# A change to a kernel

A Trainium2 kernel in Tile. Each change is traced through the code before it is run; then its result is given, and at the end why.

## The inputs

From the reference program:

~~~python
D_MODEL = 1024
BATCH = 1
SEQ = 256
DEPTH = 2
D_MIX = D_MODEL
D_ATTN = D_MIX // 2
D_POOL = D_MIX - D_ATTN
N_HEADS = 8
HEAD_DIM = D_ATTN // N_HEADS
ROT_DIM = HEAD_DIM // 4
ROPE_THETA = 500000.0
MOBA_BLOCK = 256
MOBA_TOPK = 3
Q_CHUNK = 32
POOL_WINDOWS = (2, 4, 8, 16)
N_POOL_GROUPS = len(POOL_WINDOWS)
POOL_GROUP = D_POOL // N_POOL_GROUPS
D_IN = 3 * D_ATTN + D_POOL
N_EXPERTS = 16
N_EXPERT_GROUPS = 4
EXPERTS_PER_GROUP = N_EXPERTS // N_EXPERT_GROUPS
TOP_K = 2
D_EXPERT = 512
DEEPNORM_ALPHA = (2 * DEPTH) ** 0.25
DEEPNORM_BETA = (8 * DEPTH) ** -0.25
N_MOD = 6
LN_EPS = 1e-5
NEG_INF = -1e30
kernel_name = "hymba_moba_pool_grouped_moe_deepnorm"
_drawn_inputs = setup_inputs
def setup_inputs(seed: int = 0) -> dict:
    key = jax.random.key(seed)
    ks = jax.random.split(key, 20)
    f32 = jnp.float32
    nrm = lambda k, shape, s: jax.random.normal(k, shape, f32) * s
    x = jax.random.normal(ks[0], (BATCH, SEQ, D_MODEL), f32)
    c = jax.random.normal(ks[1], (BATCH, D_MODEL), f32)
    w_mod = nrm(ks[2], (DEPTH, D_MODEL, N_MOD * D_MODEL), 0.5 * D_MODEL ** -0.5)
    b_mod = nrm(ks[3], (DEPTH, N_MOD * D_MODEL), 0.02)
    w_in = nrm(ks[4], (DEPTH, D_MODEL, D_IN), D_MODEL ** -0.5)
    col_scale = jnp.concatenate([jnp.ones((2 * D_ATTN,), f32),
                                 jnp.full((D_ATTN,), DEEPNORM_BETA, f32),
                                 jnp.ones((D_POOL,), f32)])
    w_in = w_in * col_scale
    w_pool = nrm(ks[5], (DEPTH, N_POOL_GROUPS, POOL_GROUP, POOL_GROUP), POOL_GROUP ** -0.5 * DEEPNORM_BETA)
    pool_scale = 1.0 + nrm(ks[6], (DEPTH, D_POOL), 0.1)
    w_out = nrm(ks[7], (DEPTH, D_MIX, D_MODEL), D_MIX ** -0.5 * DEEPNORM_BETA)
    ln1_g = 1.0 + nrm(ks[8], (DEPTH, D_MODEL), 0.05)
    ln1_b = nrm(ks[9], (DEPTH, D_MODEL), 0.02)
    w_router = nrm(ks[10], (D_MODEL, N_EXPERTS), D_MODEL ** -0.5)
    router_bias = nrm(ks[11], (N_EXPERTS,), 0.01)
    w_gate = nrm(ks[12], (DEPTH, N_EXPERTS, D_MODEL, D_EXPERT), D_MODEL ** -0.5)
    w_up = nrm(ks[13], (DEPTH, N_EXPERTS, D_MODEL, D_EXPERT), D_MODEL ** -0.5)
    w_down = nrm(ks[14], (DEPTH, N_EXPERTS, D_EXPERT, D_MODEL), D_EXPERT ** -0.5 * DEEPNORM_BETA)
    ln2_g = 1.0 + nrm(ks[15], (DEPTH, D_MODEL), 0.05)
    ln2_b = nrm(ks[16], (DEPTH, D_MODEL), 0.02)
    return {"x": x, "c": c, "w_mod": w_mod, "b_mod": b_mod, "w_in": w_in,
            "w_pool": w_pool, "pool_scale": pool_scale, "w_out": w_out,
            "ln1_g": ln1_g, "ln1_b": ln1_b, "w_router": w_router,
            "router_bias": router_bias, "w_gate": w_gate, "w_up": w_up,
            "w_down": w_down, "ln2_g": ln2_g, "ln2_b": ln2_b}
def setup_inputs(seed=0):
    import zlib
    import numpy as np
    out = dict(_drawn_inputs(seed))
    spreads = {}
    factors = {'b_mod': 3.182, 'pool_scale': 6.646}
    for name, (base, spread) in spreads.items():
        noise = np.random.default_rng([zlib.crc32(name.encode()), seed]).standard_normal(out[name].shape)
        drawn = base * np.exp(spread * noise) if base else spread * noise
        out[name] = __import__('jax').numpy.asarray(drawn.astype(out[name].dtype))
    for name, factor in factors.items():
        out[name] = (out[name] * factor).astype(out[name].dtype)
    return out
~~~

## The kernel

This version passes the check below. Parts that the changes do not touch are left out, as marked.

~~~python
import math
from contextlib import ExitStack
import concourse.bass as bass
import concourse.tile as tile
from concourse import mybir
from concourse._compat import with_exitstack
F = mybir.dt.float32
BF = mybir.dt.bfloat16
FR = mybir.dt.float32r
I32 = mybir.dt.int32
AF = mybir.ActivationFunctionType
OP = mybir.AluOpType
AX = mybir.AxisListType
D = 1024
S = 256
DEPTH = 2
NH = 8
DH = 64
NE = 16
DE = 512
CAP = 64
NPAIR = NE // 2
WINDOWS = (2, 4, 8, 16)
ALPHA = (2 * DEPTH) ** 0.25
EPS = 1e-5
NEG = -1e30
NS = 21
SCRATCH = 2048
OFF = 1000.0
class Stream:
    def __init__(self, nc, pool, limit):
        self.nc, self.pool, self.limit = nc, pool, limit
        self.items, self.tiles = [], {}
        self.issued = 0
        self.live = 0
    def add(self, key, src):
        self.items.append((key, src))
    def pump(self):
        while self.issued < len(self.items) and self.live < self.limit:
            key, src = self.items[self.issued]
            self.issued += 1
            if callable(src):
                src()
                continue
            t = self.pool.tile([128, 2048], F, name="wr")
            v = t[:, 0:src.shape[1] * src.shape[2]].rearrange("p (a b) -> p a b", a=src.shape[1])
            self.nc.sync.dma_start(v, src)
            self.tiles[key] = v
            self.live += 1
    def allow(self, limit):
        self.limit = limit
        self.pump()
    def get(self, key):
        return self.tiles[key]
    def free(self, key):
        del self.tiles[key]
        self.live -= 1
        self.pump()
@with_exitstack
def tile_trunk(ctx, tc, x, c, w_mod, b_mod, w_in, w_pool, pool_scale, w_out, ln1_g, ln1_b,
               w_router, router_bias, w_gate, w_up, w_down, ln2_g, ln2_b, rope_t, out):
    nc = tc.nc
    V, A, P, T = nc.vector, nc.scalar, nc.gpsimd, nc.tensor
    const = ctx.enter_context(tc.tile_pool(name="const", bufs=1))
    ring = ctx.enter_context(tc.tile_pool(name="ring", bufs=NS))
    big = ctx.enter_context(tc.tile_pool(name="big", bufs=1))
    s2p = ctx.enter_context(tc.tile_pool(name="s2p", bufs=5))
    s1p = ctx.enter_context(tc.tile_pool(name="s1p", bufs=3))
    tiny = ctx.enter_context(tc.tile_pool(name="tiny", bufs=2))
    psp = ctx.enter_context(tc.tile_pool(name="psp", bufs=8, space=bass.MemoryType.PSUM))
    ctx.enter_context(tc.manual_schedule())
    def ps():
        return psp.tile([128, 512], F, name="ps")
    def slot(dt=F):
        return ring.tile([128, 2048], dt, name="wr")
    def s2(n=512):
        return s2p.tile([128, 512], F, name="s2")[:, :n]
    st = Stream(nc, ring, 1)
    def add_mod(l, v):
        for q in range(4):
            st.add(("m", l, v, q), w_mod[l].rearrange("(p k) n -> p k n", k=8)
                   [:, 2 * q:2 * q + 2, v * D:(v + 1) * D])
    def add_in(l):
        w = w_in[l].rearrange("(k p) n -> p k n", p=128)
        for q in range(4):
            st.add(("in", l, "qk", q), w[:, 2 * q:2 * q + 2, 0:D])
        for i, nm in ((3, "p"), (2, "v")):
            for q in range(2):
                st.add(("in", l, nm, q), w[:, 4 * q:4 * q + 4, i * 512:(i + 1) * 512])
    def add_out(l):
        for q in (2, 3, 0, 1):
            st.add(("out", l, q), w_out[l].rearrange("(k p) n -> p k n", p=128)[:, 2 * q:2 * q + 2, :])
    def pieces(nm, i):
        last = i == NPAIR - 1
        if nm == "d":
            return [(0, 2, 0), (2, 4, 0), (0, 2, 1), (2, 3, 1), (3, 4, 1)] if last else [(0, 4, 0), (0, 4, 1)]
        return [(0, 4, 0), (4, 6, 0), (6, 8, 0)] if last and nm == "u" else [(0, 4, 0), (4, 8, 0)]
    def add_pair(l, i):
        for nm, w in (("g", w_gate), ("u", w_up), ("d", w_down)):
            for q, (k0, k1, n) in enumerate(pieces(nm, i)):
                for e in (2 * i, 2 * i + 1):
                    st.add((nm, l, e, q), w[l, e].rearrange("(p k) n -> p k n", p=128)[:, k0:k1, n * 512:(n + 1) * 512])
    xt = big.tile([128, 2, D], F, name="xt")
    wps = {}
    def load_wp(l):
        wps[l] = const.tile([128, 4, 128], F, name="wp", bufs=1)
        nc.sync.dma_start(wps[l], w_pool[l].rearrange("g c e -> c g e"))
    add_mod(0, 1)
    st.add("x", lambda: nc.sync.dma_start(xt, x[0].rearrange("(t p) d -> p t d", p=128)))
    add_mod(0, 0)
    for l in range(DEPTH):
        add_in(l)
        st.add(("wp", l), lambda l=l: load_wp(l))
        for v in (2, 4, 3):
            add_mod(l, v)
        add_out(l)
        add_mod(l, 5)
        if l + 1 < DEPTH:
            add_mod(l + 1, 1)
        for i in range(NPAIR):
            add_pair(l, i)
        if l + 1 < DEPTH:
            add_mod(l + 1, 0)
    cc = const.tile([128, 8], F, name="cc")
    st.pump()
    nc.sync.dma_start(cc, c.rearrange("a (p k) -> (a p) k", k=8))
    st.allow(5)
    condT = const.tile([128, 8, 32], F, name="condT")
    P.memset(condT, 0.0)
    th = tiny.tile([128, 8], F, name="th")
    A.activation(th, cc, AF.Tanh, scale=0.5)
    V.tensor_scalar(th, th, 0.5, 0.5, op0=OP.mult, op1=OP.add)
    V.tensor_mul(condT[:, :, 0], th, cc)
    NV = DEPTH * 6
    first = slot()
    brow, zt = first[:, 0:D], first[:, D:D + 512]
    A.dma_start(brow[0:NV], b_mod.rearrange("l (v d) -> (l v) d", d=D))
    norms = (ln1_g, ln1_b, ln2_g, ln2_b)
    P.memset(zt[0:32], 0.0)
    for j, a in enumerate(norms):
        A.dma_start(zt[4 * j:4 * j + 4], a.rearrange("l (n d) -> (l n) d", n=2))
    for j, v in enumerate((2, 5)):
        A.dma_start(zt[16 + 4 * j:20 + 4 * j], b_mod[:, v * D:(v + 1) * D].rearrange("l (n d) -> l n d", n=2))
    psrow = s2(128)[0:8]
    A.dma_start(psrow, pool_scale.rearrange("l (g p) -> (l g) p", p=128))
    cs = const.tile([128, 2, 16], F, name="cs")
    A.dma_start(cs, rope_t)
    wr = const.tile([128, 8, 32], F, name="wr_")
    P.memset(wr, 0.0)
    A.dma_start(wr[:, :, 0:NE], w_router.rearrange("(p k) e -> p k e", k=8))
    rb = const.tile([128, NE], F, name="rb")
    A.dma_start(rb, bass.AP(tensor=router_bias.tensor, offset=router_bias.offset, ap=[[0, 128], [1, NE]]))
    st.allow(NS - 1)
    jp = s2p.tile([128, 128], I32, name="s2")
    P.iota(jp, pattern=[[1, 128]], base=0, channel_multiplier=-1)
    ident = const.tile([128, 128], F, name="ident")
    V.tensor_scalar(ident, jp, 0.0, None, op0=OP.is_equal)
    mhalf = const.tile([128, 1], F, name="mhalf")
    V.memset(mhalf, -0.5)
    mask = const.tile([128, 128], F, name="mask")
    V.tensor_scalar(mask, jp, 0.0, NEG, op0=OP.is_gt, op1=OP.mult)
    tri = const.tile([128, 128], BF, name="tri")
    V.tensor_scalar(tri, jp, 0.0, None, op0=OP.is_gt)
    ones = const.tile([128, 128], BF, name="ones")
    V.memset(ones, 1.0)
    onesf = const.tile([128, 1], F, name="onesf")
    V.memset(onesf, 1.0)
    slots = const.tile([128, 128], F, name="slots")
    P.iota(slots, pattern=[[1, 128]], base=-int(OFF), channel_multiplier=0, allow_small_or_imprecise_dtypes=True)
    selm = const.tile([128, 2], F, name="selm")
    V.tensor_add(selm, ident[:, 0:64:32], ident[:, 64:128:32])
    sel16 = const.tile([128, 32], F, name="sel16")
    V.reduce_sum(sel16, ident.rearrange("p (j e) -> p e j", e=32), axis=AX.X)
    before = const.tile([128, 4, 4], F, name="before")
    V.memset(before, 0.0)
    for i in range(1, 4):
        V.memset(before[:, i, 0:i], 1.0)
    firstw = const.tile([128, 4], F, name="firstw")
    for g in range(4):
        V.memset(firstw[:, g:g + 1], 4.0 - g)
    rcnt = const.tile([128, 4, 16], F, name="rcnt")
    P.iota(rcnt, pattern=[[0, 4], [1, 16]], base=1, channel_multiplier=0, allow_small_or_imprecise_dtypes=True)
    for g, w in enumerate(WINDOWS):
        V.tensor_scalar(rcnt[:, g], rcnt[:, g], float(w), None, op0=OP.min)
    V.reciprocal(rcnt, rcnt)
    pscol = const.tile([128, 8], F, name="pscol")
    bcol = const.tile([128, 2, 8, 16], F, name="bcol")
    rowz = const.tile([128, 512], BF, name="rowz")
    selz = const.tile([128, 32], BF, name="selz")
    def bias_cols():
        t_ = ps()
        T.transpose(t_[:, 0:8], psrow, ident[0:8, 0:8])
        A.copy(pscol, t_[:, 0:8])
        b = ps()
        bv = b[:, 0:256].rearrange("p (m k r) -> p m k r", m=2, k=8)
        for k in range(8):
            T.transpose(bv[:, 0, k, 0:NV], brow[0:NV, k * 128:(k + 1) * 128], ident[0:NV, 0:NV])
            T.transpose(bv[:, 1, k, 0:NV], brow[0:NV, k::8], ident[0:NV, 0:NV])
        A.copy(bcol[:, :, :, 0:NV], bv[:, :, :, 0:NV])
    def row_parts():
        z = ps()
        id3 = s2(96)
        V.tensor_copy(id3[0:32].rearrange("p (g r) -> p g r", g=3), ident[0:32, None, 0:32].to_broadcast([32, 3, 32]))
        T.matmul(z[0:96], id3[0:32], zt[0:32], start=True, stop=True)
        zr, zb = s2(), s2p.tile([128, 512], BF, name="s2")
        P.memset(rowz, 0.0)
# ... lines 207 to 212 left out
        V.tensor_copy(rowz[64:96], zr[64:96])
        V.tensor_add(selz, ident[:, 0:32], ident[:, 32:64])
        V.tensor_add(selz, selz, ident[:, 64:96])
    colt = {}
    gb = {}
    macc = {}
    def mod_mm(l, v):
        acc = ps()
        for q in range(4):
            w = st.get(("m", l, v, q))
            for kk in range(2):
                for n in range(2):
                    j = 2 * kk + n
                    T.matmul(acc[32 * j:32 * j + 32, :], condT[:, 2 * q + kk, :], w[:, kk, n * 512:(n + 1) * 512],
                             start=(q == 0), stop=(q == 3))
            st.free(("m", l, v, q))
        macc[l, v] = acc
    def mod_fin(l, v):
        acc = macc.pop((l, v))
        part = s2()
        A.copy(part, acc)
        if v == 5:
            return lambda: spread(l, v, [(selm[:, n:n + 1], part) for n in range(2)])
        b = ps()
        for k in range(4):
            T.transpose(b[:, k * 128:(k + 1) * 128], part[:, k * 128:(k + 1) * 128], ident)
        col = const.tile([128, 8], F, name=f"col{v}", bufs=2)
        V.reduce_sum(col.rearrange("p (n k) -> p n k", n=2),
                     b.rearrange("p (k o n r) -> p n k o r", k=4, o=2, n=2)[:, :, :, :, 0], axis=AX.X)
        V.scalar_tensor_tensor(col, col, 1.0 if v == 1 else 0.0, bcol[:, 0, :, 6 * l + v], op0=OP.add, op1=OP.add)
        colt[l, v] = col
    def spread(l, v, parts):
        t = big.tile([128, D], F, name="gb")
        for n, (sel, src) in enumerate(parts):
            b = ps()
            r = 16 + 4 * (2, 5).index(v) + 2 * l + n
            T.matmul(b, sel.to_broadcast([128, 128]), src, start=True, stop=False)
            T.matmul(b, selz[:, r:r + 1].to_broadcast([128, 128]), rowz, start=False, stop=True)
            A.copy(t[:, n * 512:(n + 1) * 512], b)
        gb[l, v] = t
    def mod_dve(l, v, acc):
        for q in range(4):
            w = st.get(("m", l, v, q))
            for kk in range(2):
                k = 2 * q + kk
                if k == 0:
                    V.tensor_scalar(acc, w[:, kk], condT[:, k, 0:1], None, op0=OP.mult)
                else:
                    V.scalar_tensor_tensor(acc, w[:, kk], condT[:, k, 0:1], acc, op0=OP.mult, op1=OP.add)
            st.free(("m", l, v, q))
    def mod_dve_fin(l, v, acc):
        if v == 2:
            spread(l, v, [(onesf, acc[:, n * 512:(n + 1) * 512]) for n in range(2)])
            return
        col = const.tile([128, 8], F, name=f"col{v}", bufs=2)
        for h in range(2):
            b = ps()
            for k in range(4):
                T.transpose(b[:, k * 128:(k + 1) * 128], acc[:, 4 * h + k::8], ident)
            V.reduce_sum(col[:, 4 * h:4 * h + 4], b.rearrange("p (k r) -> p k r", k=4), axis=AX.X)
        V.scalar_tensor_tensor(col, col, 1.0 if v == 4 else 0.0, bcol[:, 1, :, 6 * l + v], op0=OP.add, op1=OP.add)
        colt[l, v] = col
    def stats(src):
        b = tiny.tile([128, 2, 6], F, name="bn")
        for h in range(2):
            V.bn_stats(b[:, h, :], src[:, h * 512:(h + 1) * 512])
        return stats_end(b)
    def stats_end(b):
        mv = tiny.tile([128, 2], F, name="mv")
        V.bn_aggr(mv, b)
        rs = tiny.tile([128, 1], F, name="rs")
        V.tensor_scalar_add(rs, mv[:, 1:2], EPS)
        P.tensor_tensor(rs, rs, mhalf, op=OP.pow)
        return mv, rs
    def plain(dst, src):
        mv, rs = stats(src)
        V.tensor_scalar(dst, src, mv[:, 0:1], rs, op0=OP.subtract, op1=OP.mult)
    def affine(dst, src, tmp, G, B, st_=None):
        mv, rs = st_ or stats(src)
        V.scalar_tensor_tensor(tmp, src, mv[:, 0:1], G, op0=OP.subtract, op1=OP.mult)
        V.scalar_tensor_tensor(dst, tmp, rs, B, op0=OP.mult, op1=OP.add)
    def norm_rows(l, j):
        w = slot()
        ts = [w[:, 0:D], w[:, D:2 * D]]
        for i, t in enumerate(ts):
            for n in range(2):
                r = 4 * (j + i) + 2 * l + n
                b = ps()
                T.matmul(b, selz[:, r:r + 1].to_broadcast([128, 128]), rowz, start=True, stop=True)
                A.copy(t[:, n * 512:(n + 1) * 512], b)
        return ts
# ... lines 304 to 316 left out
    def mixer(l, hT, xn, ready):
        pq = [[ps(), ps()] for _ in range(2)]
        def qk_mm(t):
            for q in range(4):
                w = st.get(("in", l, "qk", q))
                for kk in range(2):
                    for n in range(2):
                        k = 2 * q + kk
                        T.matmul(pq[t][n], hT[:, k, t * 128:(t + 1) * 128], w[:, kk, n * 512:(n + 1) * 512],
                                 start=(k == 0), stop=(k == 7))
                if t:
                    st.free(("in", l, "qk", q))
# ... lines 329 to 332 left out
        qk = big.tile([128, 2, D], F, name="xn")
# ... lines 334 to 339 left out
        acc = {2: acc2[:, 0:D], 4: acc2[:, D:2 * D]}
# ... lines 341 to 346 left out
        def fin_shift():
            mod_dve_fin(l, 2, acc[2])
            mod_dve_fin(l, 4, acc[4])
            acc[3] = slot()[:, 0:D]
# ... lines 351 to 361 left out
        SB = zw[:, 1088:1904].rearrange("p (g s) -> p g s", g=3)
        SA = slot()[:, 0:1088].rearrange("p (g s) -> p g s", g=4)
# ... lines 364 to 394 left out
        nm = tiny.tile([128, 3, 8], F, name="nm", bufs=1)
        sm = tiny.tile([128, 3, 8], F, name="sm", bufs=1)
        def softmax(i, Pt, bk, n, nh):
            for o in range(2):
                v = bk[o].rearrange("p (c s) -> p c s", c=nh)
                V.tensor_add(v[:, :, n - 128:n], v[:, :, n - 128:n], mask[:, None, :].to_broadcast([128, nh, 128]))
                V.tensor_reduce(nm[:, i, o:2 * nh:2], v, axis=AX.X, op=OP.max, negate=True)
                for c_ in range(nh):
                    j = 2 * c_ + o
                    A.activation(Pt[:, c_, o], v[:, c_], AF.Exp, bias=nm[:, i, j:j + 1], accum_out=sm[:, i, j:j + 1])
        def normal(i, Pt, n, nh):
            V.reciprocal(sm[:, i, 0:2 * nh], sm[:, i, 0:2 * nh])
            V.tensor_mul(Pt, Pt, sm[:, i, 0:2 * nh].rearrange("p (c o) -> p c o", o=2)[:, :, :, None]
                         .to_broadcast([128, nh, 2, n]))
# ... lines 409 to 431 left out
        catT = big.tile([128, 8, S], F, name="hT")
# ... lines 433 to 443 left out
        G, B = norm_rows(l, 0)
# ... lines 445 to 448 left out
        py = [[ps(), ps()] for _ in range(2)]
        def out_mm(t):
            for n in range(2):
                for q in (2, 3, 0, 1):
                    w = st.get(("out", l, q))
                    for kk in range(2):
                        k = 2 * q + kk
                        T.matmul(py[t][n], catT[:, k, t * 128:(t + 1) * 128], w[:, kk, n * 512:(n + 1) * 512],
                                 start=(q == 2 and kk == 0), stop=(q == 1 and kk == 1))
                    if t == 1 and n == 1:
                        st.free(("out", l, q))
        sc2, g1 = colt[l, 4], gb[l, 2]
        wrp = const.tile([128, 8, 32], F, name="wrp", bufs=1)
        P.tensor_mul(wrp, wr, sc2[:, :, None].to_broadcast([128, 8, 32]))
        def norms_of(t):
            z = xn2[t]
            bn = tiny.tile([128, 2, 6], F, name="bn")
            for n in range(2):
                c0 = slice(n * 512, (n + 1) * 512)
                V.tensor_mul(z[:, c0], py[t][n], g1[:, c0])
                V.scalar_tensor_tensor(z[:, c0], xt[:, t, c0], ALPHA, z[:, c0], op0=OP.mult, op1=OP.add)
                V.bn_stats(bn[:, n, :], z[:, c0])
            affine(xt[:, t], z, z, G, B, stats_end(bn))
            plain(z, xt[:, t])
        def turn(t):
            for h in range(2):
                b = ps()
                for k in range(4):
                    T.transpose(b[:, k * 128:(k + 1) * 128], xn2[t][:, 4 * h + k::8], ident)
                A.copy(xnT[:, 4 * h:4 * h + 4, t * 128:(t + 1) * 128], b.rearrange("p (k s) -> p k s", k=4))
# ... lines 479 to 501 left out
        sh2 = colt[l, 3]
# ... lines 503 to 507 left out
        rbias = const.tile([128, 1], F, name="rbias", bufs=1)
        A.copy(rbias, bb[:, 0:1])
        rpart = s2(S)
        def logits(t):
            bl = ps()
            for k in range(8):
                j = k % 4
                T.matmul(bl[32 * j:32 * j + 32, 0:128], wrp[:, k, :], xnT[:, k, t * 128:(t + 1) * 128],
                         start=(k < 4), stop=(k >= 4))
            A.activation(rpart[:, t * 128:(t + 1) * 128], bl[:, 0:128], AF.Identity, bias=rbias)
        xh = big.tile([128, 2, D], FR, name="hT")
        xl = big.tile([128, 2, D], FR, name="xn")
        def split(t):
            P.tensor_sub(xl[:, t], xn2[t], xh[:, t].bitcast(F))
# ... lines 522 to 563 left out
    def pool_out(l, res, catT):
        wp = wps[l]
        for g2 in range(2):
            b = ps()
            for i in range(2):
                g = 2 * g2 + i
                T.matmul(b[:, i * 256:(i + 1) * 256], wp[:, g, :], res[g], start=True, stop=True)
            for i in range(2):
                g = 2 * g2 + i
                A.activation(catT[:, 4 + g, :], b[:, i * 256:(i + 1) * 256], AF.Identity,
                             scale=pscol[:, 4 * l + g:4 * l + g + 1])
    def router(l, lg, xh, xn2, split, gate):
        def tn(shape, name, dt=F):
            return tiny.tile([128] + shape, dt, name=name, bufs=1)
# ... lines 578 to 594 left out
        V.tensor_tensor(gt, sj, si, op=OP.is_gt)
        V.tensor_tensor(eq, sj, si, op=OP.is_equal)
# ... lines 597 to 599 left out
        V.reduce_sum(rk, gt, axis=AX.X)
        tp = tn([8, 4], "r_tp")
        V.scalar_tensor_tensor(tp, rk, 1.5, se, op0=OP.is_lt, op1=OP.mult)
# ... lines 603 to 605 left out
        V.reduce_max(gm, gs, axis=AX.X)
# ... lines 607 to 609 left out
        V.reduce_max(gm, fg, axis=AX.X)
        V.tensor_tensor(fg, fg, gm[:, :, None].to_broadcast([128, 2, 4]), op=OP.is_equal)
        M = tn([2, 16], "r_M", BF)
        V.scalar_tensor_tensor(M.rearrange("p t (g e) -> p (t g) e", g=4), rk, 1.5,
                               fg.rearrange("p t g -> p (t g)")[:, :, None].to_broadcast([128, 8, 4]),
                               op0=OP.is_lt, op1=OP.mult)
        pb = ps()
        pos = pb[:, 0:32].rearrange("p (t e) -> p t e", t=2)
        T.matmul(pos[:, 0], tri, M[:, 0], start=True, stop=True)
        T.matmul(pos[:, 1], ones, M[:, 0], start=True, stop=False)
        T.matmul(pos[:, 1], tri, M[:, 1], start=False, stop=True)
        pc = ps()
        T.matmul(pc[:, 0:16], ones, M[:, 0], start=True, stop=False)
        T.matmul(pc[:, 0:16], ones, M[:, 1], start=False, stop=True)
        posm = tn([2, 16], "r_posm")
        V.scalar_tensor_tensor(posm, M, -OFF, pos, op0=OP.mult, op1=OP.add)
        def rest():
            gates = tn([2, 16], "r_gates")
            V.tensor_mul(gates, ex, M)
            V.reduce_sum(mx, gates, axis=AX.X)
            V.reciprocal(mx, mx)
            V.tensor_scalar(mx, mx, 0.5, None, op0=OP.mult)
            V.tensor_mul(gates, gates, mx[:, :, None].to_broadcast([128, 2, 16]))
            cnt = tiny.tile([128, 17], I32, name="r_cnt", bufs=1)
            V.tensor_copy(cnt[:, 0:16], pc[:, 0:16])
            V.reduce_max(cnt[:, 16:17], pc[:, 0:16], axis=AX.X)
            return gates, cnt
        return posm, rest
    def experts(l, xh, xl, posm, rest):
        sc2, sh2 = colt[l, 4], colt[l, 3]
        XE, GC, STt, GU, ACT, AT, O = {}, {}, {}, {}, {}, {}, {}
        SX, SG = {}, {}
        def onehot(i):
            e0 = 2 * i
            Sx = s2p.tile([128, 2, 4, 64], FR, name="s2")
            for t in range(2):
                V.tensor_tensor(Sx[:, t], slots[:, None, 0:64].to_broadcast([128, 4, 64]),
                                posm[:, t, e0:e0 + 4, None].to_broadcast([128, 4, 64]), op=OP.is_equal)
            SX[i] = Sx
        def gated(i):
            Sg = s2().rearrange("p (t e s) -> p t e s", t=2, e=4)
            V.tensor_mul(Sg, SX[i].bitcast(F), gates[:, :, 2 * i:2 * i + 4, None].to_broadcast([128, 2, 4, 64]))
            SG[i] = Sg
        def gather(i):
            Sx = SX[i]
            xe = slot().rearrange("p (k s) -> p k s", k=8)
            for h in range(4):
                b = ps()
                for k in range(2):
                    n = 0
                    for t in range(2):
                        for xs in (xh, xl):
                            T.matmul(b[:, k * 256:(k + 1) * 256], xs[:, t, 2 * h + k::8],
                                     Sx[:, t].rearrange("p e s -> p (e s)"), start=(n == 0), stop=(n == 3))
                            n += 1
                for k in range(2):
                    kk = 2 * h + k
                    o = xe[:, kk]
                    if h % 2:
                        V.tensor_scalar(o, b[:, k * 256:(k + 1) * 256], sc2[:, kk:kk + 1], sh2[:, kk:kk + 1],
                                        op0=OP.mult, op1=OP.add)
                    else:
                        A.activation(o, b[:, k * 256:(k + 1) * 256], AF.Identity, scale=sc2[:, kk:kk + 1],
                                     bias=sh2[:, kk:kk + 1])
            XE[i] = XE[i + 1] = xe
        def scatter(i):
            for j in range(2):
                b = ps()
                for t in range(2):
                    T.transpose(b[:, t * 128:(t + 1) * 128], SG[i][:, t, 2 * j:2 * j + 2].rearrange("p e s -> p (e s)"), ident)
                so = s1p.tile([128, S], FR, name="sT", bufs=3)
                V.tensor_scalar(so, b[:, 0:S], 0.0, None, op0=OP.is_gt)
                gc = tiny.tile([128, 1], F, name="gc", bufs=3)
                V.reduce_sum(gc, b[:, 0:S], axis=AX.X)
                STt[i + j], GC[i + j] = so, gc
        def gate_up(i):
            bs = {}
            for nm in ("g", "u"):
                bs[nm] = ps()
                for q, (k0, k1, _) in enumerate(pieces(nm, i)):
                    for k in range(k0, k1):
                        for j in range(2):
                            c0 = 128 * (i % 2) + 64 * j
                            T.matmul(bs[nm][64 * j:64 * j + 64, :], XE[i][:, k, c0:c0 + 64],
                                     st.get((nm, l, 2 * i + j, q))[:, k - k0, :], start=(k == 0), stop=(k == 7))
                    for j in range(2):
                        st.free((nm, l, 2 * i + j, q))
                if i == NPAIR - 1 and nm == "g":
                    for t in range(2):
                        for n in range(2):
                            combine_mm(i - 1, t, n, XB[t][n], False, False)
            GU[i] = bs
        def silu(i):
            bs = GU.pop(i)
            th = s2()
            A.activation(th, bs["g"], AF.Tanh, scale=0.5)
            V.scalar_tensor_tensor(th, th, 1.0, bs["g"], op0=OP.add, op1=OP.mult)
            a = s2()
            V.tensor_mul(a, th, bs["u"])
            ACT[i] = a
        def act_t(i):
            b = ps()
            for k in range(4):
                T.transpose(b[:, k * 128:(k + 1) * 128], ACT[i][:, k::4], ident)
            a = s2().rearrange("p (k s) -> p k s", k=4)
            A.copy(a, b.rearrange("p (k s) -> p k s", k=4))
            AT[i] = a
        def down(i):
            last = i == NPAIR - 1
            w = slot(FR)
            O[i] = oh, ol = w[:, 0:D], w[:, D:2 * D]
            bo = [ps(), ps()]
            for q, (k0, k1, n) in enumerate(pieces("d", i)):
                for k in range(k0, k1):
                    for j in range(2):
                        T.matmul(bo[n][64 * j:64 * j + 64, :], AT[i][:, k, 64 * j:64 * j + 64],
                                 st.get(("d", l, 2 * i + j, q))[:, k - k0, :], start=(k == 0), stop=(k == 3))
                for j in range(2):
                    st.free(("d", l, 2 * i + j, q))
                if k1 < 4:
                    continue
                o = s2()
                c0 = slice(n * 512, (n + 1) * 512)
                V.scalar_tensor_tensor(o, bo[n], GC[i], g2[:, c0], op0=OP.mult, op1=OP.mult)
                if last and n:
                    break
                A.copy(oh[:, c0], o)
                V.tensor_sub(ol[:, c0], o, oh[:, c0].bitcast(F))
            if last:
                for t in range(2):
                    combine_mm(i, t, 0, XB[t][0], False)
                    V.bn_stats(bn[t][:, 0, :], XB[t][0])
                for t in range(2):
                    T.matmul(XB[t][1], STt[i][:, t * 128:(t + 1) * 128].bitcast(F), o, start=False, stop=True)
                    V.bn_stats(bn[t][:, 1, :], XB[t][1])
        def combine_mm(i, t, n, b, start=True, stop=True):
            for j, o in enumerate(O[i]):
                T.matmul(b, STt[i][:, t * 128:(t + 1) * 128], o[:, n * 512:(n + 1) * 512],
                         start=(start and j == 0), stop=(stop and j == 1))
        def combine(i, ts=(0, 1)):
            for t in ts:
                for n in range(2):
                    c0 = slice(n * 512, (n + 1) * 512)
                    b = ps()
                    combine_mm(i, t, n, b)
                    V.tensor_add(xt[:, t, c0], xt[:, t, c0], b)
        bn = [tiny.tile([128, 2, 6], F, name="bnx") for _ in range(2)]
        def over(e, base, n, w0, w1, xo):
            pe = tiny.tile([128, 2], F, name="o_pe", bufs=1)
            V.tensor_scalar(pe, posm[:, :, e], -float(base), None, op0=OP.add)
            Sx = s2p.tile([128, 2, 128], FR, name="s2")
            V.tensor_tensor(Sx[:, :, 0:n], slots[:, None, 0:n].to_broadcast([128, 2, n]),
                            pe[:, :, None].to_broadcast([128, 2, n]), op=OP.is_equal)
            Sg = s2(256).rearrange("p (t s) -> p t s", t=2)
            V.tensor_mul(Sg[:, :, 0:n], Sx[:, :, 0:n].bitcast(F), gates[:, :, e, None].to_broadcast([128, 2, n]))
            xe = xo.rearrange("p (k s) -> p k s", k=8)
            for h in range(2):
                b = ps()
                for k in range(4):
                    m = 0
                    for t in range(2):
                        for xs in (xh, xl):
                            T.matmul(b[:, k * 128:k * 128 + n], xs[:, t, 4 * h + k::8], Sx[:, t, 0:n],
                                     start=(m == 0), stop=(m == 3))
                            m += 1
                for k in range(4):
                    kk = 4 * h + k
                    V.tensor_scalar(xe[:, kk, 0:n], b[:, k * 128:k * 128 + n], sc2[:, kk:kk + 1], sh2[:, kk:kk + 1],
                                    op0=OP.mult, op1=OP.add)
            b = ps()
            for t in range(2):
                T.transpose(b[0:n, t * 128:(t + 1) * 128], Sg[:, t, 0:n], ident)
            sg = s2(S)
            V.tensor_copy(sg[0:n], b[0:n, 0:S])
            bs = []
            for w in (w_gate, w_up):
                acc = ps()
                for q in range(4):
                    t_ = (w0, w1)[q % 2].rearrange("p (k n) -> p k n", k=2)
                    P.dma_start(t_, w[l, e].rearrange("(p k) n -> p k n", p=128)[:, 2 * q:2 * q + 2, :])
                    for kk in range(2):
                        k = 2 * q + kk
                        T.matmul(acc[0:n, :], xe[:, k, 0:n], t_[:, kk, :], start=(k == 0), stop=(k == 7))
                bs.append(acc)
            th = s2()
            A.activation(th[0:n], bs[0][0:n], AF.Tanh, scale=0.5)
            V.scalar_tensor_tensor(th[0:n], th[0:n], 1.0, bs[0][0:n], op0=OP.add, op1=OP.mult)
            a = s2()
            V.tensor_mul(a[0:n], th[0:n], bs[1][0:n])
            b = ps()
            for k in range(4):
                T.transpose(b[:, k * 128:k * 128 + n], a[0:n, k::4], ident[0:n, 0:n])
            aT = s2().rearrange("p (k s) -> p k s", k=4)
            V.tensor_copy(aT[:, :, 0:n], b.rearrange("p (k s) -> p k s", k=4)[:, :, 0:n])
            bo = [ps(), ps()]
            for k in range(4):
                t_ = (w0, w1)[k % 2]
                P.dma_start(t_, w_down[l, e].rearrange("(p k) n -> p k n", p=128)[:, k, :])
                for m in range(2):
                    T.matmul(bo[m][0:n, :], aT[:, k, 0:n], t_[:, m * 512:(m + 1) * 512], start=(k == 0), stop=(k == 3))
            o = xo
            for m in range(2):
                V.tensor_mul(o[0:n, m * 512:(m + 1) * 512], bo[m][0:n], g2[0:n, m * 512:(m + 1) * 512])
            for t in range(2):
                for m in range(2):
                    b = ps()
                    T.matmul(b, sg[0:n, t * 128:(t + 1) * 128], o[0:n, m * 512:(m + 1) * 512], start=True, stop=True)
                    V.tensor_add(xt[:, t, m * 512:(m + 1) * 512], xt[:, t, m * 512:(m + 1) * 512], b)
        def past():
            w_ = slot()
            ws = w_[:, 0:D], w_[:, D:2 * D], slot()[:, 0:D]
            most = nc.values_load(cnt[0:1, 16:17], min_val=0, max_val=S)
            with tc.If(most > CAP):
                for e in range(NE):
                    ce = nc.values_load(cnt[0:1, e:e + 1], min_val=0, max_val=S)
                    with tc.If(ce > CAP):
                        over(e, CAP, 128, *ws)
                        with tc.If(ce > CAP + 128):
                            over(e, CAP + 128, S - CAP - 128, *ws)
        g2 = gb[l, 5]
        st.allow(NS - 1)
        onehot(0)
        gather(0)
        gates, cnt = rest()
        for t in range(2):
            A.activation(xt[:, t], xt[:, t], AF.Copy, scale=ALPHA)
        for i in range(NPAIR):
            if i == NPAIR - 3:
                st.allow(NS - 5)
            more = i % 2 and i + 1 < NPAIR
            if more:
                onehot(i + 1)
                gated(i + 1)
            if i == NPAIR - 2:
                past()
                nrm = norm_rows(l, 2)
            gate_up(i)
            if i == 0:
                st.allow(NS - 2)
                gated(0)
                scatter(0)
                if l + 1 < DEPTH:
                    mod_fin(l + 1, 1)
            silu(i)
            if 0 < i < NPAIR - 1:
                combine(i - 1, (0, 1) if more else (0,))
            act_t(i)
            if more:
                gather(i + 1)
                scatter(i + 1)
            elif 0 < i < NPAIR - 1:
                combine(i - 1, (1,))
            if i == NPAIR - 2:
                XB = [[ps() for _ in range(2)] for _ in range(2)]
                for t in range(2):
                    for n in range(2):
                        T.matmul(XB[t][n], ident, xt[:, t, n * 512:(n + 1) * 512], start=True, stop=False)
            down(i)
        def norm(t, c0, c1, dst, mv, rs, between=None):
            b = XB[t][c0 // 512][:, c0 % 512:c0 % 512 + c1 - c0]
            V.scalar_tensor_tensor(dst, b, mv[:, 0:1], nrm[0][:, c0:c1], op0=OP.subtract, op1=OP.mult)
            if between:
                between()
            V.scalar_tensor_tensor(dst, dst, rs, nrm[1][:, c0:c1], op0=OP.mult, op1=OP.add)
        def norm_aside(t, c0, c1, dst, mv, rs):
            nb = tiny.tile([128, 1], F, name="nb", bufs=1)
            V.scalar_tensor_tensor(nb, mv[:, 0:1], -1.0, rs, op0=OP.mult, op1=OP.mult)
            A.activation(dst, XB[t][c0 // 512][:, c0 % 512:c0 % 512 + c1 - c0], AF.Identity, scale=rs, bias=nb)
            P.tensor_mul(dst, dst, nrm[0][:, c0:c1])
            P.tensor_add(dst, dst, nrm[1][:, c0:c1])
        mv2 = tiny.tile([128, 2, 2], F, name="mv2", bufs=1)
        rs2 = tiny.tile([128, 2], F, name="rs2", bufs=1)
        for t in range(2):
            V.bn_aggr(mv2[:, t], bn[t])
        V.tensor_scalar_add(rs2, mv2[:, :, 1], EPS)
        P.tensor_tensor(rs2, rs2, mhalf.to_broadcast([128, 2]), op=OP.pow)
        return [(mv2[:, t], rs2[:, t:t + 1]) for t in range(2)], norm, norm_aside
    mod_mm(0, 1)
    bias_cols()
    mod_fin(0, 1)
    for l in range(DEPTH):
        hT = big.tile([128, 8, S], F, name="hT")
        xn = big.tile([128, 2, D], F, name="xn")
        if l == 0:
            mod_mm(0, 0)
            for t in range(2):
                mv, rs = stats(xt[:, t])
                V.tensor_scalar(xn[:, t], xt[:, t], mv[:, 0:1], rs, op0=OP.subtract, op1=OP.mult)
            mod_fin(0, 0)
            def ready(t):
                enter(0, t, hT, xn)
                if t:
                    row_parts()
        else:
            mod_mm(l, 0)
            def ready(t):
                b = tiny.tile([128, 2, 6], F, name="bn")
                for n in range(2):
                    o = xt[:, t, n * 512:(n + 1) * 512]
                    norm(t, n * 512, (n + 1) * 512, o, *ends[t])
                    V.bn_stats(b[:, n, :], o)
                mv, rs = stats_end(b)
                V.tensor_scalar(xn[:, t], xt[:, t], mv[:, 0:1], rs, op0=OP.subtract, op1=OP.mult)
                if not t:
                    mod_fin(l, 0)
                enter(l, t, hT, xn)
        xh, xl, xn2, lg, split, gate = mixer(l, hT, xn, ready)
        r = router(l, lg, xh, xn2, split, gate)
        ends, norm, norm_aside = experts(l, xh, xl, *r)
    rest = xt[:, 1, 512:D]
    for t, a, b in ((0, 0, 512), (0, 512, D), (1, 0, 512)):
        norm(t, a, b, xt[:, t, a:b], *ends[t], (lambda: norm_aside(1, 512, D, rest, *ends[1])) if t == a == 0 else None)
        nc.sync.dma_start(out[0, t * 128:(t + 1) * 128, a:b], xt[:, t, a:b])
    nc.scalar.dma_start(out[0, 128:256, 512:D], rest)
_INS = ["x", "c", "w_mod", "b_mod", "w_in", "w_pool", "pool_scale", "w_out", "ln1_g", "ln1_b", "w_router",
        "router_bias", "w_gate", "w_up", "w_down", "ln2_g", "ln2_b"]
def _rope_table():
    import numpy as np
    inv = np.float32(500000.0) ** (-(np.arange(8, dtype=np.float32) * np.float32(2.0) / np.float32(16)))
    ang = np.arange(S, dtype=np.float32)[:, None] * inv[None, :].astype(np.float32)
    t = np.concatenate([np.cos(ang), np.sin(ang)], axis=1).astype(np.float32)
    return np.ascontiguousarray(t.reshape(2, 128, 16).transpose(1, 0, 2))
def kernel(**inputs):
# ... lines 933 to 936 left out
    from concourse.bass_utils import run_bass_kernel_spmd as _run
    nc = _bacc.Bacc("TRN2", target_bir_lowering=False, num_devices=1, dynamic_dma_scratch_size=SCRATCH)
    arrays, args = {}, []
    inputs = dict(inputs)
    inputs["rope"] = _rope_table()
    for name in _INS + ["rope"]:
        a = _np.ascontiguousarray(inputs[name])
        arrays[f"in_{name}_dram"] = a
        args.append(nc.dram_tensor(f"in_{name}_dram", a.shape, _mybir.dt.from_np(a.dtype), kind="ExternalInput").ap())
    args.append(nc.dram_tensor("out_0_dram", (1, S, D), _mybir.dt.float32, kind="ExternalOutput").ap())
    with _tile.TileContext(nc) as tc:
        tile_trunk(tc, *args)
    r = _run(nc, [arrays], core_ids=[0])
    return r.results[0]["out_0_dram"]
~~~

## The check

Each version is built for the chip and then run in the instruction-level simulator with its race detector on. The run must end, and the outputs must be finite and agree with the reference within bounds. A version can fail by a data race, a semaphore race, a deadlock, NaN or inf, wrong values, a read of memory that it has not written, or a refusal by the build. The simulator fills memory that was never written with NaN and refuses most reads of bytes that still belong to an earlier tile. Tile gives a tile its slot at its first write; tiles of one tag take their slots in the order in which the code first writes them, while other ready work may be reordered; a deadlock over slots is found when the kernel is built. The race detector takes semaphore waits and drains, with what follows from them, as order. Queue order serves between TensorE's matmuls and transposes, except in the row-tile case below; on another engine it does not order a compute instruction's write after an earlier compute instruction's read, whatever the distance. It also counts as data races, when nothing orders them, two engines on one PSUM bank and 32-partition quadrant, reads included; two matmuls from different row tiles of one tiling mode into one bank and quadrant; and two Pool instructions in which different Q7 cores both read or both write the same 16 partitions, the cores being counted from each operand's start partition. A wait on an engine's compute instruction covers its earlier compute instructions. Most reads of SBUF or PSUM bytes last written under another tensor's name are refused, padding included.

## Change 1, to the kernel above

~~~diff
--- before.py
+++ after.py
@@ -122,8 +122,25 @@
         if l + 1 < DEPTH:
             add_mod(l + 1, 0)
     cc = const.tile([128, 8], F, name="cc")
-    st.pump()
-    nc.sync.dma_start(cc, c.rearrange("a (p k) -> (a p) k", k=8))
+    A.dma_start(cc, c.rearrange("a (p k) -> (a p) k", k=8))
+    NV = DEPTH * 6
+    first = slot()
+    brow, zt = first[:, 0:D], first[:, D:D + 512]
+    wrow = first[:, D + 512:D + 512 + 8 * NE]
+    A.dma_start(brow[0:NV], b_mod.rearrange("l (v d) -> (l v) d", d=D))
+    psrow = s2(128)[0:8]
+    A.dma_start(psrow, pool_scale.rearrange("l (g p) -> (l g) p", p=128))
+    norms = (ln1_g, ln1_b, ln2_g, ln2_b)
+    P.memset(zt[0:32], 0.0)
+    for j, a in enumerate(norms):
+        A.dma_start(zt[4 * j:4 * j + 4], a.rearrange("l (n d) -> (l n) d", n=2))
+    for j, v in enumerate((2, 5)):
+        A.dma_start(zt[16 + 4 * j:20 + 4 * j], b_mod[:, v * D:(v + 1) * D].rearrange("l (n d) -> l n d", n=2))
+    cs = const.tile([128, 2, 16], F, name="cs")
+    A.dma_start(cs, rope_t)
+    A.dma_start(wrow, w_router.rearrange("(p k) e -> p (k e)", k=8))
+    rb = const.tile([128, NE], F, name="rb")
+    A.dma_start(rb, bass.AP(tensor=router_bias.tensor, offset=router_bias.offset, ap=[[0, 128], [1, NE]]))
     st.allow(5)
     condT = const.tile([128, 8, 32], F, name="condT")
     P.memset(condT, 0.0)
@@ -131,25 +148,9 @@
     A.activation(th, cc, AF.Tanh, scale=0.5)
     V.tensor_scalar(th, th, 0.5, 0.5, op0=OP.mult, op1=OP.add)
     V.tensor_mul(condT[:, :, 0], th, cc)
-    NV = DEPTH * 6
-    first = slot()
-    brow, zt = first[:, 0:D], first[:, D:D + 512]
-    A.dma_start(brow[0:NV], b_mod.rearrange("l (v d) -> (l v) d", d=D))
-    norms = (ln1_g, ln1_b, ln2_g, ln2_b)
-    P.memset(zt[0:32], 0.0)
-    for j, a in enumerate(norms):
-        A.dma_start(zt[4 * j:4 * j + 4], a.rearrange("l (n d) -> (l n) d", n=2))
-    for j, v in enumerate((2, 5)):
-        A.dma_start(zt[16 + 4 * j:20 + 4 * j], b_mod[:, v * D:(v + 1) * D].rearrange("l (n d) -> l n d", n=2))
-    psrow = s2(128)[0:8]
-    A.dma_start(psrow, pool_scale.rearrange("l (g p) -> (l g) p", p=128))
-    cs = const.tile([128, 2, 16], F, name="cs")
-    A.dma_start(cs, rope_t)
     wr = const.tile([128, 8, 32], F, name="wr_")
     P.memset(wr, 0.0)
-    A.dma_start(wr[:, :, 0:NE], w_router.rearrange("(p k) e -> p k e", k=8))
-    rb = const.tile([128, NE], F, name="rb")
-    A.dma_start(rb, bass.AP(tensor=router_bias.tensor, offset=router_bias.offset, ap=[[0, 128], [1, NE]]))
+    P.tensor_copy(wr[:, :, 0:NE], wrow.rearrange("p (k e) -> p k e", k=8))
     st.allow(NS - 1)
     jp = s2p.tile([128, 128], I32, name="s2")
     P.iota(jp, pattern=[[1, 128]], base=0, channel_multiplier=-1)
@@ -818,8 +819,7 @@
         def past():
             w_ = slot()
             ws = w_[:, 0:D], w_[:, D:2 * D], slot()[:, 0:D]
-            most = nc.values_load(cnt[0:1, 16:17], min_val=0, max_val=S)
-            with tc.If(most > CAP):
+            with tc.If(most > CAP, preferred_fallthrough_block=False):
                 for e in range(NE):
                     ce = nc.values_load(cnt[0:1, e:e + 1], min_val=0, max_val=S)
                     with tc.If(ce > CAP):
@@ -840,11 +840,12 @@
             if more:
                 onehot(i + 1)
                 gated(i + 1)
+            gate_up(i)
             if i == NPAIR - 2:
                 past()
                 nrm = norm_rows(l, 2)
-            gate_up(i)
             if i == 0:
+                most = nc.values_load(cnt[0:1, 16:17], min_val=0, max_val=S)
                 st.allow(NS - 2)
                 gated(0)
                 scatter(0)
@@ -885,13 +886,13 @@
         P.tensor_tensor(rs2, rs2, mhalf.to_broadcast([128, 2]), op=OP.pow)
         return [(mv2[:, t], rs2[:, t:t + 1]) for t in range(2)], norm, norm_aside
     mod_mm(0, 1)
-    bias_cols()
-    mod_fin(0, 1)
     for l in range(DEPTH):
         hT = big.tile([128, 8, S], F, name="hT")
         xn = big.tile([128, 2, D], F, name="xn")
         if l == 0:
+            bias_cols()
             mod_mm(0, 0)
+            mod_fin(0, 1)
             for t in range(2):
                 mv, rs = stats(xt[:, t])
                 V.tensor_scalar(xn[:, t], xt[:, t], mv[:, 0:1], rs, op0=OP.subtract, op1=OP.mult)
~~~

### Trace

1. The hunks, in order.
- H1: drops `st.pump()`. Moves the `cc` load from SP to ScalarE's queue. Moves `first = slot()` (tag `wr`, 21 slots), the loads of `brow`, `psrow` (tag `s2`), `zt`, `cs`, `rb` and the `zt` memset ahead of `st.allow(5)`. Adds `wrow = first[:, 1536:1664]`, loaded from `w_router`.
- H2: removes those lines from the old place. `wr[:, :, 0:NE]` is now filled by `P.tensor_copy` from `wrow`.
- H3: `past()` loses its load of `most`; the `If` gains `preferred_fallthrough_block=False`.
- H4: `gate_up(i)` moves ahead of `past()` and `norm_rows(l, 2)`; `most` is loaded from `cnt[0:1, 16:17]` at `i == 0`. Touches tags `ps` (8 banks) and `wr`.
- H5: `bias_cols()` and `mod_fin(0, 1)` move into the `l == 0` branch around `mod_mm(0, 0)`.

2. H1, `wrow`. Columns 1536 to 1663 lie inside 2048 and are clear of `brow` (0 to 1023) and `zt` (1024 to 1535). Source row p holds `w_router[8p+k, e]` at k*16+e, and `wrow.rearrange("p (k e) -> p k e", k=8)` undoes that, so `wr[p, k, e]` is unchanged. The DMA writes all 128 partitions by 128 columns, exactly what the copy reads.

3. H2, the Pool neighbours. `P.memset(wr, 0.0)` and the copy both write `wr` from partition 0 over 128 partitions, so each Q7 core keeps its own 16 partitions, for source and destination alike. Both operands are fp32 in SBUF, legal for GpSimd. Columns 16 to 31 stay zero from the memset. Tile tracks the write after write on `wr` and the read of `first` after its DMA.

4. H1, ring count at the start. `first` is now the first tile written under `wr`. `st.allow(5)` issues m(0,1,0..3), the `x` load and m(0,0,0); `st.allow(NS - 1)` raises the stream to 20 live. With `first` that is 21 of 21. The readers of `first` are the new copy, `bias_cols` and the `zt` matmul in `row_parts`; the copy needs only the const tile `wr`, so it adds no slot wait. Items 5 to 8 of the stream are m(0,0,*), within the first 20, so `mod_mm(0, 0)` finds them resident.

5. H5, banks. `mod_mm(0, 1)` takes `acc` (1); `bias_cols` takes `t_` and `b` (3); `mod_mm(0, 0)` takes a second `acc` (4); `mod_fin(0, 1)` takes `b` (5 of 8). `bcol` is written in `bias_cols` before `mod_fin(0, 1)` reads `bcol[:, 0, :, 1]`. `macc[0, 1]` and `macc[0, 0]` are separate keys and separate tiles. `colt[0, 1]` is still set ahead of `mixer`. Tag `s2` holds `psrow`, `jp` and one `part`: 3 of 5. `enter` and part of `row_parts` are left out.

6. H3/H4, the moved read. `cnt` is written in `rest()` by `V.reduce_max(cnt[:, 16:17], pc[:, 0:16], axis=AX.X)`, called before the loop, so the load at `i == 0` follows its writer. `most` is assigned in `experts`, and `past` is a closure of `experts` called at i = 6, so the name is bound. The value now stays in registers from i = 0 to i = 6 in each layer. On the new keyword the Trainium skill does not say; it names a branch layout and alters no operand.

7. H4, banks across the `If`. For i = 0 to 5 and i = 7 the order is unchanged apart from the load. At i = 6 `gate_up(6)` now allocates `bs["g"]` and `bs["u"]`, read only in `silu(6)`, after `past()`. Can `over` live in the other 6 banks? Its gather banks `b` are drained into `xe` at once; the transpose bank is drained into `sg`; `bs` holds 2 until `th` and `a` are formed; `bo` holds 2, drained into `o` before the four final banks. The required peak is 2 or 3, so 5 of 8 with the held pair. Other banks at that point: `combine(4, ...)`, `gather(6)`, `scatter(6)` and `down(5)` all have their readers before i = 6, and `XB` is allocated later. `norm_rows` takes one bank at a time beside the held pair. Nothing inside the `If` reads `GU[6]`, so its partial sums are untouched. This closes if a free bank can be taken out of turn.

8. Is out-of-turn allocation in use already? `w_`, `xo` and the stream tiles have mixed lifetimes under one tag, and `pq` and `py` hold banks over other `ps()` calls; in `experts`, `XB` holds 4 banks from i = 6 through `gate_up(7)` (2), `act_t(7)` (1) and `down(6)`, `down(7)` (2 each), which is 7 further tiles over 4 free banks. Slots therefore come from a free pool, and step 7 stands.

9. H4, ring slots at i = 6. The limit is 16 from `st.allow(NS - 5)` at i = 5. A full pair is 12 pieces; pair 7 has 2×2 g, 3×2 u and 5×2 d, 20 pieces. Other `wr` tiles live at `past()`: XE[6] (shared with XE[7]), O[5] (read in `combine(5)` after `silu(6)`), `w_` and `xo`: 4. O[4] is released in iteration 5. `norm_rows` adds one, held to the end, as `w_` and `xo` are released. Demand at the `If` is at most 16 + 4 = 20.

10. What has the stream issued before the `If` now? `gate_up(6)` frees 8 pieces (g and u of experts 12, 13), each `free` pumping one more. At the end of iteration 5 the live count is 16: pair 6's 12 pieces and g(7)'s 4, since earlier frees above the limit pump nothing. After `gate_up(6)`: d(6) 4, g(7) 4, u(7) 6, d(7) 2, again 16. Each new tile replaces one whose last reader is a matmul of `gate_up(6)`, now ahead of the `If`, so no slot depends on work behind the block. The first writes of `w_` and `xo` sit inside the `If` and need 2 slots: 16 + XE + O[5] = 18, leaving 3.

11. After the `If`. `nrm` makes 19, or 21 if `w_` and `xo` are still counted; their release depends only on the block. `down(6)` takes `slot(FR)` after O[5] is consumed by `combine(5, (0,))` and `combine(5, (1,))`. Then 16 + XE + `nrm` + O[6] = 19, and O[7] makes 20 at most. The count fits.

12. Values. `over` adds into `xt` after `combine(4)` and before `combine(5)`, as before; `gate_up` touches no `xt` at i = 6. Tag `s2` at the `If` is unchanged, since `gate_up` allocates none, and `gate_up(6)` reads XE[6], written by `gather(6)` in iteration 5.

13. Weighing. No printed line gives an unordered access, an unwritten read or a slot cycle. The riskiest new thing is the pair of `ps` banks of `GU[6]` held across the `If` in `past()`; it is closed by the count of 5 of 8 banks and by `V.tensor_mul(o[0:n, ...], bo[m][0:n], ...)` draining `bo` before the last banks. The remaining risks are a build-time slot deadlock around the block, and a refusal over the keyword or the long-lived `most` register. The forecast is a pass.

Verdict before the run: it passes the check (chance of passing: 77 in 100).

### Result

The version deadlocked.

~~~text
DeadlockException: Deadlock detected!
Tile ps_2046 (needed by I-2024, BassTileConditionalBlock from kernel.py::822) is waiting for a slot of tag 'ps' (without tag= or offset=, a tile's tag is its name) of pool 'psp' (bufs=8); only 2 of that tag's slots are held (by ps_1972, ps_1997), but this control-flow block can't start until as many are free as its body uses.
If the tiles on a line above must be live at the same time, raise bufs= for their tag or give some of them another tag.
  line 948, in kernel: with _tile.TileContext(nc) as tc:
~~~

## Trying a fix

The block at line 822, `with tc.If(most > CAP, preferred_fallthrough_block=False)`, wants more free `ps` slots than it finds. Only ps_1972 and ps_1997 are held, so 6 of 8 are free, and its body must use at least 7. Each `over` calls `ps()` 12 times: 2 in the gather, 1 transpose, 2 `bs`, 1 transpose, 2 `bo`, 4 outputs. The block reserves what its body uses, not the peak of 2 or 3 live banks that step 7 counted. The held pair is `bs["g"]` and `bs["u"]` of `gate_up(6)`, read in `silu(6)` behind the block, so waiting frees neither. Putting `gate_up(i)` ahead of `past()` set it off. The block needs its banks with no such pair open. Draining by an earlier `silu(6)` would hold `ACT[6]` in the 5-slot tag `s2` instead. So `past()` alone goes back ahead.

~~~diff
--- before.py
+++ after.py
@@ -841,7 +841,8 @@
                 onehot(i + 1)
                 gated(i + 1)
+            if i == NPAIR - 2:
+                past()
             gate_up(i)
             if i == NPAIR - 2:
-                past()
                 nrm = norm_rows(l, 2)
             if i == 0:
~~~

At the block every earlier `ps` tile has its readers in iteration 5 or before, and `GU[6]` and `XB` are not yet written, so all 8 banks can come free, as in the passing kernel. `norm_rows` then takes banks one at a time beside the pair, and its ring slot fits: 16 + XE + O[5] + `nrm` is 19 of 21. What remains is a hidden fault in the early `most` register or in the start-up moves, neither of which shows a conflict. Chance of passing: 86 in 100.

The patched version passed the check.

The pass confirms that the block starts once no `ps` tile is held across it, and the patch cures the fault. It gives up one part of the change, `gate_up(6)` ahead of `past()`; `norm_rows(l, 2)` stays behind `gate_up(6)`. The early `most` load, the keyword and the start-up moves passed together, and the patched version was not run on a chip. No other printed line opens a bank pair across this block.

## Why change 1 failed

The deciding rule comes from the message: a control-flow block whose tiles of a tag are all first written inside it starts only when as many slots of that tag are free as its body uses, up to `bufs`. Holding tiles that the body does not use, and whose readers stand behind the block in a fixed order (here `tc.manual_schedule()`), therefore closes a cycle when the slots left free are fewer than the tiles that the body creates, counted up to `bufs`, even if the body's live tiles would fit in them. Before the change `past()` came ahead of `gate_up(6)`, and every earlier `ps` tile had its last reader by iteration 5, so nothing was held across the block.

On a chip. The build stops while the instructions are being ordered, so no program exists and nothing reaches a chip.

The trace in hindsight. Step 7 reached the place and counted the wrong quantity: "The required peak is 2 or 3, so 5 of 8 with the held pair." It assumed that the block needs at its start only the banks that the tiles inside the `If` hold at one time, as in straight-line code.

Step 8 then closed it with "Slots therefore come from a free pool, and step 7 stands". Its `ps` examples (`pq`, `py`, `XB`) are not shown to be held over a block; `XB` is first written after it.

The printed code showed that `over` creates 12 `ps` tiles per call, more than `bufs=8`, and that the passing order entered the block with no `ps` tile awaiting a later reader. Banks held across the block were thus new and unproven, and should have stayed open as the leading fault.

Step 13 is false in stating that no printed line gives a slot cycle and in calling the held pair "closed by the count of 5 of 8 banks"; it listed a slot deadlock only as a leftover risk. The ring counts of steps 9 and 10 recount correctly.

To carry over. When a change moves work ahead of a `tc.If` so that tiles are written before the block and read after it, count for that tag every tile that the body creates, up to `bufs` (the passing kernel's body creates more than 8 and its block still starts), not only its peak of live tiles, and compare with the slots left free at entry.
